# A change to a kernel

A Trainium2 kernel in raw Bass. Each change is traced through the code before it is run; then its result is given, and at the end why.

## The inputs

From the reference program:

~~~python
D_MODEL = 1024
BATCH = 1
SEQ = 2048
DEPTH = 1
SSM_HEADS = 16
SSM_HEAD_DIM = 64
SSM_INNER = SSM_HEADS * SSM_HEAD_DIM
SSM_GROUPS = 4
SSM_HEADS_PER_GROUP = SSM_HEADS // SSM_GROUPS
SSM_STATE = 128
SSM_CONV = 4
SSM_CHUNK = 128
SSM_CONV_DIM = SSM_INNER + 2 * SSM_GROUPS * SSM_STATE
ATTN_HEAD_DIM = 64
ATTN_SLOTS = 8
ATTN_PATTERNS = ((128, 1), (512, 4), (2048, 16))
ATTN_GROUPS = len(ATTN_PATTERNS)
ATTN_Q_WIDTH = ATTN_GROUPS * ATTN_SLOTS * ATTN_HEAD_DIM
ATTN_KV_WIDTH = ATTN_SLOTS * ATTN_HEAD_DIM
ATTN_BLOCK = 128
SC_WIDTH = 512
SC_CONV = 3
N_BRANCH = 3
NORM_EPS = 1e-6
SPLITS = (
    SSM_INNER,
    SSM_CONV_DIM,
    SSM_HEADS,
    ATTN_Q_WIDTH,
    ATTN_KV_WIDTH,
    ATTN_KV_WIDTH,
    ATTN_KV_WIDTH,
    SC_WIDTH,
    SC_WIDTH,
    SC_WIDTH,
    SC_WIDTH,
    N_BRANCH * D_MODEL,
)
IN_WIDTH = sum(SPLITS)
SPLIT_OFFSETS = tuple(int(o) for o in np.cumsum(SPLITS)[:-1])
kernel_name = "hybrid_ssd_dilated_attn_shortconv"
def setup_inputs(seed: int = 0) -> dict:
    key = jax.random.key(seed)
    ks = jax.random.split(key, 16)
    def nrm(k, shape, scale):
        return jax.random.normal(k, shape, jnp.float32) * scale
    x = nrm(ks[0], (BATCH, SEQ, D_MODEL), 1.0)
    norm_pre = 1.0 + nrm(ks[1], (DEPTH, D_MODEL), 0.05)
    norm_post = 1.0 + nrm(ks[2], (DEPTH, D_MODEL), 0.05)
    w_in = nrm(ks[3], (DEPTH, D_MODEL, IN_WIDTH), D_MODEL ** -0.5)
    ssm_conv_w = nrm(ks[4], (DEPTH, SSM_CONV, SSM_CONV_DIM), SSM_CONV ** -0.5)
    ssm_conv_b = nrm(ks[5], (DEPTH, SSM_CONV_DIM), 0.01)
    dt0 = jnp.exp(jax.random.uniform(ks[6], (DEPTH, SSM_HEADS), jnp.float32,
                                     math.log(1e-3), math.log(1e-1)))
    dt_bias = dt0 + jnp.log(-jnp.expm1(-dt0))
    a_log = jnp.log(jax.random.uniform(ks[7], (DEPTH, SSM_HEADS), jnp.float32, 1.0, 16.0))
    d_skip = 1.0 + nrm(ks[8], (DEPTH, SSM_HEADS), 0.05)
    ssm_norm = 1.0 + nrm(ks[9], (DEPTH, SSM_INNER), 0.05)
    sc_conv_w = nrm(ks[10], (DEPTH, SC_CONV, SC_WIDTH), SC_CONV ** -0.5)
    p_ssm = nrm(ks[11], (DEPTH, SSM_INNER, D_MODEL), SSM_INNER ** -0.5)
    p_attn = nrm(ks[12], (DEPTH, ATTN_KV_WIDTH, D_MODEL), ATTN_KV_WIDTH ** -0.5)
    p_sc = nrm(ks[13], (DEPTH, SC_WIDTH, D_MODEL), SC_WIDTH ** -0.5)
    w_out = nrm(ks[14], (DEPTH, D_MODEL, D_MODEL), D_MODEL ** -0.5)
    return {"x": x, "norm_pre": norm_pre, "norm_post": norm_post, "w_in": w_in,
            "ssm_conv_w": ssm_conv_w, "ssm_conv_b": ssm_conv_b, "dt_bias": dt_bias,
            "a_log": a_log, "d_skip": d_skip, "ssm_norm": ssm_norm, "sc_conv_w": sc_conv_w,
            "p_ssm": p_ssm, "p_attn": p_attn, "p_sc": p_sc, "w_out": w_out}
def setup_inputs(seed=0):
    import zlib
    import numpy as np
    out = dict(_drawn_inputs(seed))
    spreads = {}
    factors = {'ssm_conv_b': 6.037, 'd_skip': 9.164}
    for name, (base, spread) in spreads.items():
        noise = np.random.default_rng([zlib.crc32(name.encode()), seed]).standard_normal(out[name].shape)
        drawn = base * np.exp(spread * noise) if base else spread * noise
        out[name] = __import__('jax').numpy.asarray(drawn.astype(out[name].dtype))
    for name, factor in factors.items():
        out[name] = (out[name] * factor).astype(out[name].dtype)
    return out
~~~

## The kernel

This version passes the check below. Parts that the changes do not touch are left out, as marked.

~~~python
import itertools
from contextlib import ExitStack
import concourse.bass as bass
from concourse import mybir
F32 = mybir.dt.float32
F32R = mybir.dt.float32r
ALU = mybir.AluOpType
ACT = mybir.ActivationFunctionType
P = 128
SEQ, DM = 2048, 1024
KC = DM // P
TILES = SEQ // P
# ... lines 13 to 16 left out
HALF = SEQ // 2
# ... lines 18 to 81 left out
    first = {"z": C_Z, "xbc": C_XBC, "q": C_Q, "k": C_Q + 3 * KV, "v": C_Q + 4 * KV, "g": C_G, "gates": C_MERGE}[kind]
# ... lines 83 to 100 left out
def projection_stage(nc, w, d, kept, wt, v, v_all, ident, eps, spare, keep, last_stored):
    BPREP, TSTEP, DT, CHAIN = 1, 9, (41, 44), 46
    with ExitStack() as stack:
# ... lines 104 to 195 left out
        with nc.Block() as block:
            @block.sync
            def _(sp):
# ... lines 199 to 203 left out
                def store_set(u):
# ... lines 205 to 215 left out
                    elif kind == "v":
# ... lines 217 to 221 left out
                    elif kind == "sc":
# ... lines 223 to 335 left out
            def _(pool):
# ... lines 337 to 342 left out
                def lo(u, k):
                    pool.wait_ge(hi_made, PRODUCTS * (u - 1) + k + 1)
                    tt(w_lo[:, k], weight(u, k), w_hi[:, k], ALU.subtract).then_inc(w_made, 1)
                def add_sums(u):
# ... lines 347 to 350 left out
                    tt(sums[:, 1], sums[:, 0], a11, ALU.subtract).then_inc(sums_made, 1)
                    tt(sums[:, 2], a21, a11, ALU.subtract).then_inc(sums_made, 1)
                    pool.wait_ge(sums_made, 4 * u + 2)
                    tt(sums[:, 3], a12, sums[:, 1], ALU.subtract).then_inc(sums_made, 1)
                def first_set():
                    a11, a12, a21, a22 = (raw[m][:, 4 * k:4 * k + 4].rearrange("p c n -> p (c n)")
                                          for m in range(2) for k in range(2))
                    def split(k):
                        pool.tensor_copy(w_hi[:, k], weight(0, k)).then_inc(first_hi, 1)
                        pool.wait_ge(first_hi, k + 1)
                        tt(w_lo[:, k], weight(0, k), w_hi[:, k], ALU.subtract).then_inc(w_made, 1)
# ... lines 362 to 366 left out
                    tt(sums[:, 1], sums[:, 0], a11, ALU.subtract).then_inc(sums_made, 1)
# ... lines 368 to 370 left out
                    tt(sums[:, 2], a21, a11, ALU.subtract).then_inc(sums_made, 1)
# ... lines 372 to 374 left out
                    tt(sums[:, 3], a12, sums[:, 1], ALU.subtract).then_inc(sums_made, 1)
# ... lines 376 to 379 left out
                    tt(op_flat(5, 1), b_raw[B22], op_flat(5, 0), ALU.subtract).then_inc(op_ready[5], 1)
# ... lines 381 to 398 left out
                tt(flat_lo, raw[1].rearrange("p c n -> p (c n)"), flat_hi, ALU.subtract).then_inc(unit_made, 1)
# ... lines 400 to 495 left out
            def _(act):
# ... lines 497 to 543 left out
                def finish(u, m):
# ... lines 545 to 549 left out
                    elif kind == "v":
# ... lines 551 to 553 left out
                    elif kind == "xbc":
# ... lines 555 to 557 left out
                    elif kind == "sc" and i % 2 and m == 0:
# ... lines 559 to 624 left out
            def _(dve):
# ... lines 626 to 633 left out
                def lo_of(k, of, use):
                    dve.wait_ge(op_hi[k], use)
                    tt(op_flat(k, 1), of, op_flat(k, 0).bitcast(F32), ALU.subtract).then_inc(op_ready[k], 1)
# ... lines 637 to 650 left out
                for c in range(4):
                    stt(part(B11, c), acc[:, c], w_pre[:, c:c + 1], part(B11, c), ALU.mult, ALU.subtract).then_inc(t_made, 1)
                for c in range(4):
                    dve.wait_ge(ev_act, 5 + c)
                    dve.wait_ge(t_made, c + 1)
                    stt(acc[:, CV + c], acc[:, CV + c], w_pre[:, CV + c:CV + c + 1], part(B11, c), ALU.mult, ALU.subtract
                        ).then_inc(t_made, 1)
                dve.wait_ge(t2_hi, 4)
                tt(op_flat(1, 1), t2_raw, op_flat(1, 0).bitcast(F32), ALU.subtract).then_inc(op_ready[1], 1)
                dve.wait_ge(ev_act, 12)
                tt(b_raw[B12], b_raw[B12], b_raw[B22], ALU.subtract).then_inc(t_made, 1)
# ... lines 662 to 665 left out
                tt(b_raw[B21], b_raw[B21], t2_raw, ALU.subtract).then_inc(t_made, 1)
# ... lines 667 to 687 left out
                def finish(u):
# ... lines 689 to 693 left out
                    elif kind == "sc" and i % 2 == 0:
# ... lines 695 to 710 left out
                    elif kind == "sc":
# ... lines 712 to 718 left out
                for u in range(NSETS):
# ... lines 720 to 732 left out
                    if TSTEP <= u < TSTEP + 4:
# ... lines 734 to 736 left out
                        tt(part(B11), part(B12), part(B11), ALU.subtract).then_inc(tb_made, 1)
                        tt(part(B12), part(B12), part(B22), ALU.subtract).then_inc(tb_made, 1)
                        dve.wait_ge(tb_made, 4 * c + 2)
                        tt(part(B22), part(B22), part(B11), ALU.subtract).then_inc(tb_made, 1)
                        dve.wait_ge(tb_made, 4 * c + 3)
                        tt(part(B21), part(B21), part(B22), ALU.subtract).then_inc(tb_made, 1)
# ... lines 743 to 771 left out
                    elif (kind, i) == ("xbc", 0):
# ... lines 773 to 777 left out
                    if u == 2:
# ... lines 779 to 784 left out
                        tt(dt_w[:, :KC, HEADS:], dt_raw[:], dt_w[:, :KC, :HEADS].bitcast(F32), ALU.subtract
                           ).then_inc(dtw_made, 1)
                        dve.wait_ge(dtw_made, 3)
                        tt(dt_w[:, KC:, HEADS:], dt_sum[:], dt_w[:, KC:, :HEADS].bitcast(F32), ALU.subtract
# ... lines 789 to 838 left out
                    if u == NSETS - 1:
                        dve.wait_ge(b12_hi, 1)
                        tt(op_flat(1, 1), op_flat(1, 1).bitcast(F32), op_flat(1, 0).bitcast(F32), ALU.subtract
                           ).then_inc(b12_made, 1)
                    if u == CHAIN + 1:
# ... lines 844 to 846 left out
                        tt(t0, ps_last, v["cs"], ALU.subtract).then_inc(chain_dve, 1)
# ... lines 848 to 853 left out
def ssd_gates_stage(nc, w, d, h, wt, v, ident, eps, spare, keep, first):
    PAIRS, UNITS, ITEMS = TILES // 2, 3 * DM // P, 6
# ... lines 856 to 859 left out
    with ExitStack() as stack:
# ... lines 861 to 912 left out
        with nc.Block() as block:
# ... lines 914 to 965 left out
            def _(pool):
                def split(u, slot):
# ... lines 968 to 971 left out
                    pool.tensor_tensor(w_lo[:, slot], raw[:, 0], w_hi[:, slot], ALU.subtract).then_inc(w_made, 1)
                def chunks(i, last):
                    for k in range(2):
# ... lines 975 to 990 left out
                        elif not last:
# ... lines 992 to 1141 left out
            def _(dve):
# ... lines 1143 to 1147 left out
                dve.tensor_tensor(w_lo[:, 1], raw[:, 0], w_hi[:, 1].bitcast(F32), ALU.subtract).then_inc(w_made, 1)
# ... lines 1149 to 1194 left out
def load_first_block(sp, w, d, raw, y_lo, loaded, part):
    if part < 2:
        for c in range(4 * part, 4 * part + 4):
            sp.dma_start(y_lo[c].bitcast(F32), d["y_ssm"][c, :, :HALF]).then_inc(loaded, 16)
# ... lines 1199 to 1208 left out
FIRST_Y, FIRST_W, W_AHEAD, W_SPLIT = 4, 12, 5, 3
# ... lines 1210 to 1212 left out
def attention_stage(nc, w, d, ident, raw, y_lo, work, spare, first, split, att_all, handed, att_stored):
# ... lines 1214 to 1225 left out
    with ExitStack() as stack:
# ... lines 1227 to 1267 left out
        def evacuate(eng, rows, copy, duo):
# ... lines 1269 to 1274 left out
            elif width(g, b + 1) == 2 * P:
# ... lines 1276 to 1280 left out
        with nc.Block() as block:
            @block.sync
            def _(sp):
# ... lines 1284 to 1291 left out
                def load_v(pair, g):
# ... lines 1293 to 1300 left out
                    elif g == 1:
# ... lines 1302 to 1333 left out
                for i in range(PAIRS):
                    for g in range(3):
# ... lines 1336 to 1339 left out
                        if g == 0 and i + 1 < PAIRS:
# ... lines 1341 to 1344 left out
                            load_first_block(sp, w, d, raw, y_lo, next_loaded, i)
# ... lines 1346 to 1349 left out
            def _(pool):
# ... lines 1351 to 1364 left out
                pool.tensor_tensor(next_w_lo, raw[:, :FIRST_W], next_w_hi.bitcast(F32), ALU.subtract).then_inc(handed["w"], 1)
                for c in range(FIRST_Y):
                    pool.wait_ge(handed["y_hi"], c + 1)
                    pool.tensor_tensor(y_lo[c], y_lo[c].bitcast(F32), first_y_hi(spare, c).bitcast(F32), ALU.subtract
# ... lines 1369 to 1430 left out
            def _(act):
# ... lines 1432 to 1440 left out
                for x in range(QUADS + 1):
                    for half in range(2):
                        if x:
                            evacuate(act, 0, copy, 2 * x - 2 + half)
                        if x < QUADS:
                            exponential(4 * x + 2 * half)
                            exponential(4 * x + 2 * half + 1)
                    if x == W_AT:
                        act.wait_ge(next_loaded, 160)
                        copy(next_w_hi, raw[:, :FIRST_W]).then_inc(handed["w_hi"], 1)
                    if x in y_at:
                        c = y_at[x]
                        act.wait_ge(s_made, NS * (PAIRS - 1) + NB * (c // 2 + 1))
                        copy(first_y_hi(spare, c), y_lo[c].bitcast(F32)).then_inc(handed["y_hi"], 1)
            @block.vector
            def _(dve):
                for g in range(3):
                    dve.sem_inc(stored[g], 16 * stores[g])
                flat = lambda ap: ap.rearrange("p a k -> p (a k)")
                bands = [flat(band_runs[:]), flat(band[:]), flat(band[:])]
                def mask(j):
                    pair, (g, b) = j // NS, steps[j % NS]
                    if b == 0:
                        dve.wait_ge(stored[g], 16 * stores[g] * (pair + 1))
                    if j >= 4:
                        dve.wait_ge(exped, j - 3)
                    dve.wait_ge(s_made, j // 2 * 2 + 2)
                    n = width(g, b)
                    for sl in range(2):
                        last = dve.tensor_tensor_reduce(
                            out=scores[:, j % 4, sl, 2 * P - n:], in0=score_of(j, sl)[:, 2 * P - n:],
                            in1=bands[g][:, 2 * P - n:], scale=-HDIM ** -0.5, scalar=-NEG, op0=ALU.add, op1=ALU.min,
                            accum_out=att[g][:, b, 2 * OUT_W + sl:2 * OUT_W + sl + 1])
                    last.then_inc(masked, 1)
                def take(duo):
                    _, g, b = place(duo)
                    dve.wait_ge(o_made, duo + 1)
                    dve.tensor_copy(att[g][:, b:b + 2, :2 * OUT_W].rearrange("p b (s q) -> p b s q", q=OUT_W),
                                    ps_o[:, duo % 2].rearrange("p (b s) q -> p b s q", s=2)[:, :, :, :OUT_W]
                                    ).then_inc(o_taken, 1)
                dve.wait_ge(band_turn, 5)
                for x in range(QUADS + 2):
                    if x < QUADS:
                        mask(4 * x)
                        mask(4 * x + 1)
                    if 1 <= x <= QUADS:
                        evacuate(dve, 1, dve.tensor_copy, 2 * x - 2)
                    if x < QUADS:
                        mask(4 * x + 2)
                        mask(4 * x + 3)
                    if x >= 2:
                        take(2 * x - 4)
# ... lines 1493 to 1499 stand in the diff
    NM, UNITS, LATE, FULL, SECOND, SSM_N = DM // P, 20, 4, 8, 12, 8
    with ExitStack() as stack:
        s = Scope(nc, stack)
        y_hi_of_rest, y_lo_of_rest = s.sb("b_yhi", [P, 12, HALF], F32R), s.sb("b_ylo", [P, 8, HALF], F32R)
        y_hi = [first_y_hi(spare, c) for c in range(FIRST_Y)] + [y_hi_of_rest[:, c] for c in range(12)]
        w_hi, w_lo = (x[:].rearrange("p k (c n) -> p k c n", n=P) for x in split_keys)
        att = att_all[:, :N_ATT].rearrange("p (t g a q) -> p t g a q", t=2, g=3, q=PAIR + 4)
        g_t = att_all[:, N_ATT:N_ATT + N_GT].rearrange("p (q t) -> p q t", t=2 * P)
        flat = work[:].rearrange("p k t -> p (k t)")
        gate = flat[:, :3 * HALF].rearrange("p (b t) -> p b t", b=3)
        total = [flat[:, 3 * HALF:], total_odd[:]]
        top = s.sb("b_top", [P, 2, SLOTS])
        low = s.sb("b_low", [P, 2, 3, SLOTS])
        ex = s.sb("b_ex", [P, 2, 3, SLOTS])
        den = s.sb("b_den", [P, 2, SLOTS])
        ps = s.ps("b_ps", [P, KV // P, 2 * P])
        y_lo = y_lo_of_ssd + [y_lo_of_rest[:, c] for c in range(8)]
        y_raw = [lo.bitcast(F32) for lo in y_lo]
        sc_raw = {FIRST_SC + c: first_sc(work, c) for c in range(4)}
        ow_hi, ow_raw, m_raw, m_hi, m_lo = output_buffers(raw, work, spare, split_keys, att_all)
        att_loaded, g_loaded, low_made, ex_made, step, ex_scaled, part_made, part2_made, o_half, o_made, ya_hi_made = (
            s.sem("b_" + n) for n in ("att_loaded", "g_loaded", "low_r", "ex_r", "step", "exs_r", "part_r", "part2_r",
                                      "ohalf_r", "o_r", "yahi_r"))
        y_loaded = s.sems("b_y_loaded", 8)
        gate_loaded, gate_made, acc_made = (s.sems("b_" + n, 3) for n in ("gate_loaded", "gate_r", "acc_r"))
        partial_loaded, raw_loaded = s.sems("b_partial_loaded", 2), handed["raw_loaded"]
        w_hi_made, w_made, y_hi_made, y0_made = (handed[n] for n in ("w_hi", "w", "y_hi", "y0"))
        y1_made, share_made = s.sem("b_y1_r"), s.sem("b_share_r")
        w_first_hi, w_first_made = s.sem("b_wfirst_hi"), s.sem("b_wfirst_r")
        turned = s.sem("b_turned")
        gated = s.sem("b_gated")
        ya_made = s.sem("b_ya_r")
        y_stored = s.sem("b_y_stored")
        summed = s.sem("b_summed")
        acc_taken = s.sems("b_acc_taken", 3)
        late_loaded = s.sems("b_late_loaded", 4)
        o1_half, o1_made = s.sem("b_o1half_r"), s.sem("b_o1_r")
        def halves(t, g):
            return att[:, t, g, :, 1:1 + PAIR].rearrange("p a (s q) -> p a s q", q=HDIM)
        def share(t, g):
            return ex[:, t, g].rearrange("p (a s) -> p a s", s=2).unsqueeze(3).to_broadcast([P, SLOTS // 2, 2, HDIM])
        def chunks_of(u):
            return slice(0, 12) if u < LATE else slice(12, 16) if u < FULL else slice(0, 16)
        def raw_of(u, at):
            turn = 4 * (u - LATE + 1) % 16 if LATE <= u < FULL else 0
            return raw[:, turn - 4:turn] if turn else raw[:, at]
        def lanes(u, k):
            return [(0, 0), (1, 1)] if u < LATE else [(k, 2)] if u < FULL else [(0, 0), (1, 1), (2, 2)]
        def raw_count(u, part):
# ... lines 1549 to 1551 left out
        with nc.Block() as block:
            @block.sync
            def _(sp):
                def load_weights(first, u, branches=None):
                    m = u - (0 if first == 0 else LATE if first < SECOND else SECOND)
                    for br, (_, p, at, n) in enumerate(BRANCHES):
                        if branches is not None and br not in branches:
                            continue
                        if chunks_of(first).start <= at < chunks_of(first).stop:
                            sp.wait_ge(w_made, LATE if first == LATE else LATE + 2 + br if branches is not None else u)
                            to = raw_of(u if first == LATE else 0, slice(at, at + n))
                            sp.dma_start(to, w[p][0, :, bass.ds(m * P, P)].rearrange("(c p) n -> p c n", p=P)
                                         ).then_inc(late_loaded[u - LATE] if first == LATE else raw_loaded[at > 0], 16)
                def load_gate(lane, br, m, half):
                    block_of = (0, 2, 1)[br]
                    sp.dma_start(gate[:, lane], d["gates"][bass.ds(NM * block_of + m, 1), :, half * HALF:(half + 1) * HALF
                                                           ].rearrange("o p t -> p (o t)")).then_inc(gate_loaded[lane], 16)
                def load_y(br):
                    y, _, at, n = BRANCHES[br]
                    for c in range(n):
                        sp.dma_start(y_raw[at + c], d[y][c, :, HALF:]).then_inc(y_loaded[(at + c) // 2], 16)
                def total_of(m, half):
                    return d["merged"][bass.ds(m, 1), :, half * HALF:(half + 1) * HALF].rearrange("o p t -> p (o t)")
                def load_att(pair):
                    if pair:
                        sp.wait_ge(o_made, pair)
                        sp.wait_ge(o1_made, pair)
                    for g in (0, 2, 1):
                        if g == 1:
                            sp.wait_ge(turned, pair + 1)
                        sp.dma_start(att[:, :, g].rearrange("p t a q -> p t (a q)"),
                                     d["att"][g, pair * 2 * P:(pair + 1) * 2 * P].rearrange("(t p) a q -> p t (a q)", p=P)
                                     ).then_inc(att_loaded, 16)
                def load_late(u):
                    k = u % 2
                    sp.wait_ge(summed, max(u, LATE + 1))
                    load_gate(k, 2, u - LATE, 0)
                    sp.wait_ge(stored[k], 16 * (u // 2) + 16)
                    sp.dma_start(total[k], total_of(u - LATE, 0)).then_inc(partial_loaded[k], 16)
                for g, stores in enumerate((1, PATTERNS[1][1], 1)):
                    sp.wait_ge(att_stored[g], 16 * stores * (SLOTS // 2 + 1))
                load_att(0)
                for u in range(SECOND):
                    k = u % 2
                    merging = u < LATE or u >= FULL
                    pair = u if u < LATE else u - LATE
                    m = u if u < LATE else u - LATE
                    if u == LATE:
                        load_late(u)
                    if LATE <= u < FULL - 1:
                        load_late(u + 1)
                    for lane, br in lanes(u, k) if merging else ():
                        if u == 0:
                            sp.wait_ge(y0_made, FIRST_SC + lane + 1)
                        sp.wait_ge(summed, u + 1 if u < LATE else max(9, 2 * u - (7 if lane == 2 else 8)))
                        load_gate(lane, br, m, 0)
                    if merging:
                        if u < LATE:
                            sp.wait_ge(ya_made, pair + 1)
                        else:
                            sp.wait_ge(ya_made, LATE + 1)
                            sp.wait_ge(y_stored, 16 * (u - FULL) + 16)
                        sp.dma_start(g_t, d["g"][:, :, pair * 2 * P:(pair + 1) * 2 * P].rearrange("b p t -> p b t")
                                     ).then_inc(g_loaded, 16)
                    ahead = {LATE - 2: range(LATE, FULL), LATE - 1: (), LATE: (), LATE + 1: (), LATE + 2: ()}
                    if u in (LATE, LATE + 1):
                        load_weights(FULL, FULL, (0,) if u == LATE else (1, 2))
                    for v in ahead.get(u, (u + 2,)):
                        load_weights(next(x for x in (SECOND, FULL, LATE, 0) if v >= x), v)
                    if u == SECOND - 1:
                        sp.wait_ge(acc_made[0], SECOND - 2)
                        load_y(0)
                    if u >= FULL:
                        sp.wait_ge(gated, pair + 2)
                        sp.dma_start(d["y_attn"][:, :, pair * 2 * P:(pair + 1) * 2 * P].rearrange("b p t -> p b t"), g_t
                                     ).then_inc(y_stored, 16)
                    if u < LATE:
                        load_att(u + 1)
                    elif FULL <= u < SECOND - 1:
                        load_att(pair + 1)
                    elif u == SECOND - 1:
                        sp.wait_ge(acc_made[1], SECOND - 2)
                        load_y(1)
                        sp.wait_ge(acc_made[2], SECOND - FULL)
                        sp.wait_ge(y_stored, 16 * 4 + 16)
                        load_y(2)
                    sp.wait_ge(summed, u + 2 if u < FULL else 2 * u - 5)
                    sp.dma_start(total_of(m, 0), total[k]).then_inc(stored[k], 16)
                def second_half(i, last):
                    for k in range(2):
                        u = SECOND + 2 * i + k
                        for lane, br in lanes(SECOND, k):
                            sp.wait_ge(summed, 2 * u - (7 if lane == 2 else 8))
                            load_gate(lane, br, 2 * i + k, 1)
                        if not last:
                            load_weights(SECOND, u + 2)
                        elif k:
                            sp.wait_ge(w_made, UNITS)
                            for c in range(W_SPLIT, W_AHEAD):
                                sp.dma_start(ow_raw[c], w["w_out"][0, c * P:(c + 1) * P, :]).then_inc(out_ahead[1 + c], 16)
                            break
                        sp.wait_ge(summed, 2 * u - 5)
                        sp.dma_start(total_of(2 * i + k, 1), total[k]).then_inc(stored[k], 16)
                with sp.Fori(0, NM // 2 - 1) as i:
                    second_half(i, False)
                for k in range(2):
                    sp.wait_ge(stored[k], 16 * (SECOND // 2) + 16)
                sp.wait_ge(y_stored, 16 * (SECOND - FULL) + 16)
                sp.dma_start(g_t.rearrange("p q t -> p (q t)").rearrange("p (b n) -> p b n", n=P),
                             d["merged"][:, :, :P].rearrange("b p t -> p b t")).then_inc(out_ahead[0], 16)
                sp.wait_ge(turned, SECOND - FULL + LATE + 1)
                for c in range(W_SPLIT):
                    sp.dma_start(ow_raw[c], w["w_out"][0, c * P:(c + 1) * P, :]).then_inc(out_ahead[1 + c], 16)
                second_half(NM // 2 - 1, True)
            @block.gpsimd
            def _(pool):
                pool.sem_inc(ya_made, 1)
                pool.sem_inc(w_first_made, 1)
                tt = pool.tensor_tensor
                def split(u, k, at):
                    if at.start == 0:
                        first = slice(0, SSM_N)
                        pool.wait_ge(w_first_hi, whole_unit(u) + 1 if isinstance(u, int) else u - 3)
                        tt(w_lo[:, k, first], raw[:, first], w_hi[:, k, first].bitcast(F32), ALU.subtract
                           ).then_inc(w_first_made, 1)
                        at = slice(SSM_N, at.stop)
                    pool.wait_ge(w_hi_made, u + 1)
                    tt(w_lo[:, k, at], raw_of(u if at.start == 12 else 0, at), w_hi[:, k, at].bitcast(F32), ALU.subtract
                       ).then_inc(w_made, 1)
                def weigh(pair):
                    window = lambda g: halves(0, g)
                    pool.wait_ge(ex_scaled, pair + 1)
                    tt(halves(0, 2), halves(0, 2), share(0, 2), ALU.mult).then_inc(part2_made, 1)
                    pool.wait_ge(part_made, 2 * pair + 1)
                    tt(window(0), window(0), window(1), ALU.add).then_inc(o_half, 1)
                    pool.wait_ge(o_half, pair + 1)
                    pool.wait_ge(part2_made, pair + 1)
# ... lines 1689 to 1694 stand in the diff
                        at = slice(u * 2 * P, (u + 1) * 2 * P)
                        pool.wait_ge(ya_hi_made, u + 1)
                        tt(y_lo_of_rest[:, 4:, at], g_t, y_hi_of_rest[:, 8:, at].bitcast(F32), ALU.subtract
                           ).then_inc(ya_made, 1)
                split(SECOND + 1, 1, chunks_of(SECOND))
                with pool.Fori(SECOND // 2 + 1, UNITS // 2) as i:
                    for k in range(2):
                        split(2 * i + k, k, chunks_of(SECOND))
            @block.scalar
            def _(act):
                for k in range(2):
                    act.sem_inc(stored[k], 16)
                act.sem_inc(y_stored, 16)
                act.sem_inc(w_first_hi, 1)
                copy = lambda to, of: act.activation(to, of, ACT.Copy)
                def hi_of_y(chunks):
                    for c in chunks:
                        act.wait_ge(y_loaded[c // 2], 32)
                        copy(y_hi[c], y_raw[c]).then_inc(y_hi_made, 1)
                def split(u, k, at, raw_at):
                    if isinstance(u, int) and LATE <= u < FULL:
                        act.wait_ge(late_loaded[u - LATE], 16)
                    else:
                        act.wait_ge(raw_loaded[0], raw_at[0])
                    v = u - 2
                    if not isinstance(u, int) or v >= FULL:
                        act.wait_ge(acc_made[2], v - FULL + 1)
                    elif v >= LATE:
                        act.wait_ge(acc_made[v % 2], v // 2 + 3)
                    elif v >= 0:
                        act.wait_ge(acc_made[1], v + 1)
                    if at.start == 0:
                        first = slice(0, SSM_N)
                        copy(w_hi[:, k, first], raw[:, first]).then_inc(w_first_hi, 1)
                        act.wait_ge(raw_loaded[1], raw_at[1])
                        at = slice(SSM_N, at.stop)
                    copy(w_hi[:, k, at], raw_of(u if at.start == 12 else 0, at)).then_inc(w_hi_made, 1)
                def shares_of_windows(pair):
                    act.wait_ge(low_made, pair + 1)
                    act.activation(ex[:], low[:], ACT.Exp, scale=-1.0).then_inc(ex_made, 1)
                def scale_windows(pair):
                    act.wait_ge(ex_scaled, pair + 1)
                    for g in (1, 2):
                        for a in range(SLOTS // 2):
                            for h in range(2):
                                part = att[:, 1, g, a, 1 + h * HDIM:1 + (h + 1) * HDIM]
                                last = act.activation(part, part, ACT.Copy, scale=ex[:, 1, g, 2 * a + h:2 * a + h + 1])
                    last.then_inc(share_made, 1)
                def gates(u, use):
                    for lane, _ in use:
                        n = use_of(lane, u)
                        act.wait_ge(gate_loaded[lane], 16 * n + 16)
                        act.activation(gate[:, lane], gate[:, lane], ACT.Sigmoid).then_inc(gate_made[lane], 1)
                for c in range(FIRST_Y, SSM_N):
                    copy(y_hi[c], y_raw[c]).then_inc(y_hi_made, 1)
                for u in range(SECOND):
                    split(u + 1, (u + 1) % 2, chunks_of(u + 1), [raw_count(u + 1, part) for part in range(2)])
                    if u == 0:
                        act.wait_ge(handed["sc_loaded"], 64)
                        for c in sc_raw:
                            copy(y_hi[c], sc_raw[c]).then_inc(y_hi_made, 1)
                    if u < LATE or u > FULL:
                        shares_of_windows(u if u < LATE else u - LATE)
                        scale_windows(u if u < LATE else u - LATE)
                    elif u == FULL - 1:
                        shares_of_windows(LATE)
                    gates(u, lanes(u, u % 2))
                    if u == FULL - 1:
                        scale_windows(LATE)
                act.wait_ge(acc_made[0], SECOND - 2)
                hi_of_y(range(SSM_N))
                act.wait_ge(acc_made[1], SECOND - 2)
                hi_of_y(range(SSM_N, 12))
                act.wait_ge(acc_made[2], SECOND - FULL)
                hi_of_y(range(12, 16))
                with act.Fori(0, NM // 2 - 1) as i:
                    for k in range(2):
                        u = SECOND + 2 * i + k
                        split(u + 1, 1 - k, chunks_of(SECOND), [16 * u - 48, 32 * u - 144])
                        gates(u, lanes(SECOND, k))
                split(UNITS - 1, 1, chunks_of(SECOND), [raw_count(UNITS - 1, part) for part in range(2)])
                for u in range(UNITS - 2, UNITS):
                    gates(u, lanes(SECOND, 0))
                act.wait_ge(out_ahead[0], 16)
                act.wait_ge(acc_made[0], UNITS - 2)
                copy(m_hi[:, 0], m_raw[0]).then_inc(parts["m_hi"], 1)
                for c in range(W_SPLIT):
                    act.wait_ge(out_ahead[1 + c], 16)
                    copy(ow_hi[c], ow_raw[c]).then_inc(parts["w_hi"], 1)
            @block.tensor
            def _(pe):
                pe.sem_inc(turned, 1)
                def products(u, k, first):
                    if first != LATE:
                        pe.wait_ge(w_first_made, u + 1 if first < LATE else u - 3)
                    for lane, br in lanes(first, k):
                        _, _, at, n = BRANCHES[br]
                        if at:
                            pe.wait_ge(w_made, u + 1)
                        pe.wait_ge(acc_taken[lane], use_of(lane, u, first) + 1)
# ... lines 1795 to 1802 stand in the diff
                            pe.matmul(to, w_hi[:, k, c], y_hi[c][:, span], start=c == at, stop=False)
                            pe.matmul(to, w_hi[:, k, c], y_lo[c][:, span], start=False, stop=False)
                            last = pe.matmul(to, w_lo[:, k, c], y_hi[c][:, span], start=False, stop=c == at + n - 1)
                        last.then_inc(acc_made[lane], 1)
                        if first in (0, FULL) and lane == 1:
                            pair = u if first == 0 else u - LATE
                            pe.wait_ge(o_made, pair + 1)
                            pe.wait_ge(o1_made, pair + 1)
                            pe.wait_ge(gated, pair + 1)
                            for q in range(KV // P):
                                for x in range(2):
                                    last = pe.transpose(ps[:, q, x * P:(x + 1) * P], att[:, x, 1, q, 1:1 + PAIR], ident[:])
                            last.then_inc(turned, 1)
                for first, end in ((0, LATE), (LATE, FULL), (FULL, SECOND), (SECOND, UNITS)):
                    with pe.Fori(0, (end - first) // 2) as i:
                        for k in range(2):
                            products(first + 2 * i + k, k, first)
            @block.vector
            def _(dve):
                dve.sem_inc(gated, 1)
                dve.sem_inc(summed, 1)
                for lane in range(3):
                    dve.sem_inc(acc_taken[lane], 1)
                tt = dve.tensor_tensor
                def weigh(pair):
                    of = lambda g, at: att[:, :, g, :, 2 * OUT_W + at:2 * OUT_W + at + 2]
                    sums = lambda t: att[:, t, :, :, 0:2 * OUT_W:2 * OUT_W - 1]
                    slots = lambda ap: ap.rearrange("p t (a s) -> p t a s", s=2)
                    windows = lambda ap: ap.rearrange("p g (a s) -> p g a s", s=2)
                    dve.wait_ge(att_loaded, 48 * (pair + 1))
                    tt(slots(top[:]), of(0, 0), of(1, 0), ALU.min).then_inc(step, 1)
                    dve.wait_ge(step, 5 * pair + 1)
                    tt(slots(top[:]), slots(top[:]), of(2, 0), ALU.min).then_inc(step, 1)
                    dve.wait_ge(step, 5 * pair + 2)
                    for t in range(2):
                        last = tt(windows(low[:, t]), att[:, t, :, :, 2 * OUT_W:2 * OUT_W + 2], windows(
                            top[:, t].unsqueeze(1).to_broadcast([P, 3, SLOTS])), ALU.subtract)
                    last.then_inc(low_made, 1)
                    dve.wait_ge(ex_made, pair + 1)
                    for t in range(2):
                        last = tt(windows(low[:, t]), windows(ex[:, t]), sums(t), ALU.mult)
                    last.then_inc(step, 1)
                    dve.wait_ge(step, 5 * pair + 3)
                    dve.tensor_reduce(den[:], low[:].rearrange("p t g s -> p t s g"), mybir.AxisListType.X, ALU.add
                                      ).then_inc(step, 1)
                    dve.wait_ge(step, 5 * pair + 4)
                    dve.reciprocal(den[:], den[:]).then_inc(step, 1)
                    dve.wait_ge(step, 5 * pair + 5)
                    tt(ex[:], ex[:], den[:].unsqueeze(2).to_broadcast([P, 2, 3, SLOTS]), ALU.mult).then_inc(ex_scaled, 1)
                def add_windows(pair):
                    dve.wait_ge(ex_scaled, pair + 1)
                    for t in range(2):
                        for g in range(2 - t):
                            last = tt(halves(t, g), halves(t, g), share(t, g), ALU.mult)
                        last.then_inc(part_made, 1)
                    window = lambda g: halves(1, g)
                    dve.wait_ge(part_made, 2 * pair + 2)
                    dve.wait_ge(share_made, pair + 1)
                    tt(window(0), window(0), window(1), ALU.add).then_inc(o1_half, 1)
                    dve.wait_ge(o1_half, pair + 1)
                    tt(halves(1, 1), window(0), window(2), ALU.add).then_inc(o1_made, 1)
                def gate_attention(pair):
                    dve.wait_ge(turned, pair + 2)
                    dve.wait_ge(g_loaded, 16 * (pair + 1))
                    tt(g_t, ps[:], g_t, ALU.mult).then_inc(gated, 1)
                    if pair < 4:
                        dve.wait_ge(gated, pair + 2)
                        dve.tensor_copy(y_hi_of_rest[:, 8:, pair * 2 * P:(pair + 1) * 2 * P], g_t).then_inc(ya_hi_made, 1)
                def gate_lane(lane, n):
                    dve.wait_ge(acc_made[lane], n + 1)
                    dve.wait_ge(gate_made[lane], n + 1)
                    tt(gate[:, lane], acc[:, lane], gate[:, lane], ALU.mult).then_inc(acc_taken[lane], 1)
                def add_first(n, k, use):
                    dve.wait_ge(stored[k], 16 * use + 16)
                    dve.wait_ge(acc_taken[0], n + 2)
                    dve.wait_ge(acc_taken[1], n + 2)
                    tt(total[k], gate[:, 0], gate[:, 1], ALU.add).then_inc(summed, 1)
                def add_attention(k, lane, n):
                    dve.wait_ge(acc_taken[lane], n + 2)
                    tt(total[k], total[k], gate[:, lane], ALU.add).then_inc(summed, 1)
                def lo_of_y(chunks, base, made):
                    for c in chunks:
                        dve.wait_ge(y_hi_made, base + c + 1)
                        tt(y_lo[c], y_raw[c] if base else sc_raw.get(c, y_raw[c]), y_hi[c].bitcast(F32), ALU.subtract
                           ).then_inc(made, 1)
                for u in range(SECOND):
# ... lines 1889 to 1895 stand in the diff
                        add_windows(pair)
                    if not merging:
                        n = use_of(k, u)
                        if u == FULL - 1:
                            weigh(LATE)
                        gate_lane(k, n)
                        dve.wait_ge(partial_loaded[k], 16 * ((u - LATE) // 2 + 1))
                        add_attention(k, k, n)
                        continue
                    gate_lane(0, use_of(0, u))
                    gate_attention(pair)
                    gate_lane(1, use_of(1, u))
                    add_first(use_of(1, u), k, u // 2)
                    if u == SECOND - 1:
                        lo_of_y(range(SSM_N), 12, y1_made)
                    if u >= FULL:
                        gate_lane(2, use_of(2, u))
                        dve.wait_ge(summed, 2 * u - 6)
                        add_attention(k, 2, use_of(2, u))
                lo_of_y(range(SSM_N, 16), 12, y1_made)
                def second_unit(i, k):
                    u = SECOND + 2 * i + k
                    for lane in range(2):
                        gate_lane(lane, use_of(lane, u))
                    add_first(use_of(1, u), k, SECOND // 2 + i)
                    gate_lane(2, use_of(2, u))
                    dve.wait_ge(summed, 2 * u - 6)
                    add_attention(k, 2, use_of(2, u))
                def lo_of_w(c):
                    dve.wait_ge(parts["w_hi"], c + 1)
                    tt(y_lo[c], ow_raw[c], ow_hi[c].bitcast(F32), ALU.subtract).then_inc(parts["w"], 1)
                with dve.Fori(0, NM // 2 - 1) as i:
                    for k in range(2):
                        second_unit(i, k)
                second_unit(NM // 2 - 1, 0)
                u = UNITS - 1
                gate_lane(0, use_of(0, u))
                dve.wait_ge(parts["m_hi"], 1)
                tt(m_lo[:, 0], m_raw[0], m_hi[:, 0].bitcast(F32), ALU.subtract).then_inc(parts["m"], 1)
                lo_of_w(0)
                gate_lane(1, use_of(1, u))
                add_first(use_of(1, u), 1, UNITS // 2 - 1)
                for c in range(1, W_SPLIT):
                    lo_of_w(c)
def use_of(lane, u, first=None):
    first = first if first is not None else u if isinstance(u, int) else 12
    return u if first < 4 else 4 + (u - 4) // 2 if first < 8 else u - 8 if lane == 2 else u - 2
def output_buffers(raw, work, spare, split, att_all):
    w_hi = [split[c // 4][:].rearrange("p k (c n) -> p (k c) n", n=DM)[:, c % 4] for c in range(KC)]
# ... lines 1945 to 1950 left out
def output_stage(nc, w, d, out, eps, raw, y_lo, work, spare, split, att_all, total_odd, b_acc, total_stored, out_ahead,
                 parts):
    with ExitStack() as stack:
        s = Scope(nc, stack)
        w_hi, w_raw, m_raw, m_hi, m_lo = output_buffers(raw, work, spare, split, att_all)
        w_lo = y_lo
# ... lines 1957 to 1972 left out
        with nc.Block() as block:
# ... lines 1974 to 2048 left out
            def _(dve):
# ... lines 2050 to 2052 left out
                def lo(c, k):
                    dve.wait_ge(m_hi_made, c + 1)
                    dve.tensor_tensor(m_lo[:, k], m_raw[k], m_hi[:, k].bitcast(F32), ALU.subtract).then_inc(m_made, 1)
# ... lines 2056 to 2068 left out
                for c in range(W_SPLIT, KC):
                    dve.wait_ge(w_hi_made, c + 1)
                    dve.tensor_tensor(w_lo[c], w_raw[c], w_hi[c].bitcast(F32), ALU.subtract).then_inc(w_made, 1)
# ... lines 2072 to 2079 left out
def build(nc, w, out):
# ... lines 2081 to 2090 left out
    with ExitStack() as stack:
# ... lines 2092 to 2097 left out
        first = {n: s.sem("first_" + n + "_loaded") for n in ("k", "q0", "q1")}
# ... lines 2099 to 2111 left out
        with ExitStack() as inner:
            k = Scope(nc, inner)
            raw = k.sb("b_raw", [P, 16, P])
            y_lo = k.sb("b_ylo_ssd", [P, 8, HALF], F32R)
            y_lo = [y_lo[:, c] for c in range(8)]
            split = [k.sb("key_hi", [P, 2, SEQ], F32R), k.sb("key_lo", [P, 2, SEQ], F32R)]
            att_all = k.sb("att_all", [P, 2 * TILES * (PAIR + 4)])
            handed = {n: k.sem("handed_" + n) for n in ("w_hi", "w", "y_hi", "y0", "sc_loaded")}
# ... lines 2120 to 2123 left out
            attention_stage(nc, w, d, ident, raw, y_lo, work, spare, first, split, att_all, handed, att_stored)
            acc = k.ps("b_acc", [P, 3, HALF])
            parts = {n: k.sem("first_parts_" + n) for n in ("m_hi", "m", "w_hi", "w")}
            merge_branches_stage(nc, w, d, ident, raw, y_lo, work, spare, split, att_all, total_odd, acc, handed,
                                 att_stored, stored, out_ahead, parts)
            output_stage(nc, w, d, out, eps, raw, y_lo, work, spare, split, att_all, total_odd, acc, stored, out_ahead,
# ... lines 2130 to 2142 left out
~~~

## The check

Each version is built for the chip and then run in the instruction-level simulator with its race detector on. The run must end, and the outputs must be finite and agree with the reference within bounds. A version can fail by a data race, a semaphore race, a deadlock, NaN or inf, wrong values, a read of memory that it has not written, or a refusal by the build. The simulator fills memory that was never written with NaN and refuses most reads of bytes that still belong to an earlier tile.

## Change 1, to the kernel above

~~~diff
--- before.py
+++ after.py
@@ -1493,7 +1493,7 @@
                         take(2 * x - 3)
                     if 1 <= x <= QUADS:
                         evacuate(dve, 1, dve.tensor_copy, 2 * x - 1)
-FIRST_SC = 8
+FIRST_SC, POOL_SC = 8, 10
 BRANCHES = [("y_ssm", "p_ssm", 0, 8), ("y_sc", "p_sc", 8, 4), ("y_attn", "p_attn", 12, 4)]
 def merge_branches_stage(nc, w, d, ident, raw, y_lo_of_ssd, work, spare, split_keys, att_all, total_odd, acc,
                          handed, att_stored, stored, out_ahead, parts):
@@ -1689,6 +1689,10 @@
                     tt(halves(0, 1), window(0), window(2), ALU.add).then_inc(o_made, 1)
                 for u in range(SECOND):
                     split(u + 1, (u + 1) % 2, chunks_of(u + 1))
+                    if u == 0:
+                        for c in range(POOL_SC, 12):
+                            pool.wait_ge(y_hi_made, c + 1)
+                            tt(y_lo[c], sc_raw[c], y_hi[c].bitcast(F32), ALU.subtract).then_inc(ya_made, 1)
                     if u < LATE or u >= FULL:
                         weigh(u if u < LATE else u - LATE)
                     if u < LATE:
@@ -1795,8 +1799,10 @@
                         steps = [(c, t) for c in range(at, at + n) for t in range(2)]
                         for c, t in sorted(steps, key=lambda x: x[1]) if first == LATE else steps:
                             if first == LATE and c == at:
-                                pe.wait_ge(ya_made, 2 * t + 3)
-                            if first in (0, SECOND) and t == 0:
+                                pe.wait_ge(ya_made, 2 * t + 3 + 12 - POOL_SC)
+                            if first == 0 and t == 0 and POOL_SC <= c < 12:
+                                pe.wait_ge(ya_made, c - POOL_SC + 2)
+                            elif first in (0, SECOND) and t == 0:
                                 pe.wait_ge(y1_made if first else y0_made, c + 1)
                             span = slice(t * BANK, (t + 1) * BANK)
                             to = acc[:, lane, span]
@@ -1889,7 +1895,7 @@
                     k = u % 2
                     merging, pair = u < LATE or u >= FULL, u if u < LATE else u - LATE
                     if u == 0:
-                        lo_of_y(range(FIRST_Y, 12), 0, y0_made)
+                        lo_of_y(range(FIRST_Y, POOL_SC), 0, y0_made)
                     if merging:
                         if u != FULL:
                             weigh(pair)
~~~

### Trace

1. The diff, hunk by hunk.
 - Constants: `POOL_SC = 8, 10` adds a name; `FIRST_SC` stays 8.
 - Pool, `u == 0`: after `split(1, ...)`, two new `tt(y_lo[c], sc_raw[c], y_hi[c]...)` for c = 10, 11. Each waits `y_hi_made` and increments `ya_made`.
 - PE, LATE phase: the `ya_made` wait goes from `2t+3` to `2t+5`.
 - PE, `first == 0`: chunks 10 and 11 wait `ya_made` >= 2 and 3 instead of `y0_made` >= 11 and 12.
 - DVE, `u == 0`: `lo_of_y` covers 4..9 instead of 4..11, so `y0_made` gets six increments here instead of eight.

2. Legality of the new Pool instructions. `sc_raw` is made for FIRST_SC + 0..3, so keys 10 and 11 exist. The operands are slices of `work`, `y_hi_of_rest` and `y_lo_of_rest`, all SBUF; Pool never touches PSUM here. The bitcast form matches Pool's `y_lo_of_rest` subtraction. No space is added.

3. Are the inputs ready? ACT increments `y_hi_made` for chunks 4..7, then for 8..11 after `act.wait_ge(handed["sc_loaded"], 64)`. With four from the attention stage, chunk c is count c+1. Pool waits 11 and 12, which are the right copies, and the raw bytes were loaded before those copies.

4. Can the `y0_made` waits still be met? The first `FIRST_Y` = 4 increments come from attention; the printed Pool loop there subtracts the four chunks, though the line naming its semaphore is left out. DVE brings it to 10. SP waits `FIRST_SC + lane + 1` = 9 and 10 for lanes 0 and 1. PE waits c+1 for c = 0..9, at most 10. Chunks 10 and 11 take the new branch. Nothing printed waits for 11 or 12 on `y0_made`. In the SECOND phase every chunk falls to the `elif` and uses `y1_made`.

5. Does the new placement close a cycle? Pool's `split(1)` needs ACT's `split(1)`. ACT then makes the sc high parts without needing DVE or Pool's new output. Pool's two subtractions follow, and PE lane 1 of unit 0 can run. DVE's `weigh(0)` needs ACT's exponential, which follows the same ACT copies. No edge goes from the new Pool instructions back to PE's unit 0 result, so no cycle appears.

6. Is anything overwriting `sc_raw[10]` or `sc_raw[11]` while Pool reads? The body of `first_sc` is not printed. The gate waits suggest one HALF per chunk, with chunk 11 where `total[0]` lies. DVE writes `total[0]` in `add_first` only after `acc_taken[1]` >= 2, which follows `acc_made[1]` >= 1. PE reaches that only past its wait `ya_made` >= 3, the increment of Pool's chunk 11 instruction. Chunk 10, if under gate lane 2, is safe because that lane is first loaded at FULL.

7. The counts of `ya_made` now. Pool starts with `pool.sem_inc(ya_made, 1)`: 1. Chunk 10 gives 2, chunk 11 gives 3. The attention low parts for u = 0, 1, 2, 3 give 4, 5, 6, 7. Before, those four gave 2, 3, 4, 5. Each waiter on this semaphore has to be tested against the shift of two.
 - PE LATE, t = 0: waits 5, reached after pair 1, so columns 0..511 are done. At t = 1 it waits 7, after pair 3. Both are right.
 - PE first phase: 2 and 3 match chunks 10 and 11.
 - SP, u >= FULL: waits `LATE + 1` = 5 where the final value is 7. LATE products with their wait for 7 have run before `summed` reaches the FULL gate counts, so this is ordered another way.
 - SP, u < LATE: `sp.wait_ge(ya_made, pair + 1)` is not touched by the diff.

8. What does that last wait protect? It precedes the DMA into `g_t` for `pair`. Pool reads `g_t` in `tt(y_lo_of_rest[:, 4:, at], g_t, ...)`. Formerly pair 1's wait for 2 meant that Pool's pair 0 read had completed. Now 2 is reached by the chunk 10 subtraction, before Pool's `weigh(0)` and before the pair 0 read of `g_t`. That read raises the count to 4. For pair 0 the wait for 1 is harmless, since the buffer has no earlier use in this loop.

9. Does another wait order SP's pair 1 load after Pool's read? Follow SP through u = 0 and into u = 1.
 - `load_weights(0, 2)` waits `w_made` >= 2, which is Pool's `split(1)`, earlier than the read.
 - `load_att(1)` waits `o_made` >= 1 and `o1_made` >= 1. Pool's `o_made` comes from `weigh(0)`, again earlier. `turned` >= 2 is PE's pair 0 transposes, which need `o_made` and `gated` >= 1 only.
 - `summed` >= 2 at the end of u = 0 and before `load_gate` at u = 1. DVE's `add_first(0)` follows `gate_attention(0)`, whose copy from `g_t` raises `ya_hi_made`. DVE then does `gate_lane(1)` and `add_first`, with waits on `acc_made`, `gate_made`, `stored` and `acc_taken`. None of these depends on Pool's low part instruction.
 - `gated` is waited on by SP only for u >= FULL.
 So nothing reaches back to Pool's pair 0 `g_t` read.

10. Could program order help? Pool's read starts after `ya_hi_made` >= 1, and SP's DMA starts after DVE's later `summed` increment. Those are two branches from one DVE instruction; being usually earlier is not an order. DMA ordering gives no help either: the Trainium skill's architecture overview says engines run in parallel and synchronize only through semaphores, and calls unsynced access to the same memory a hazard. The pair 1 DMA writes all of `g_t` while Pool's `g_t` operand may still be streaming.

11. A middle and a last trip. Pair 2 waits for 3, already met before any attention low part. `o_made` >= 2, from Pool's `weigh(1)`, covers pair 0's read but not pair 1's. Pair 3 waits for 4, which is pair 0's increment; `load_att(3)` waits `o_made` >= 3 and reaches past pair 1's read, but pair 2's stays uncovered. The same hole exists on each of pairs 1, 2 and 3.

12. Is it a semaphore race? All `ya_made` increments come from Pool's in-order stream, so each wait's increment is fixed. It is merely the wrong one for SP. The unordered pair is a DMA write against a Pool read of the same SBUF bytes.

13. Weighing. No hang and no illegal operand was found. Wrong low parts would need the DMA to win, and even then they only correct the high parts. The missing order exists on every schedule, starting at SP's pair 1 load of `g_t` against Pool's pair 0 subtraction, so the race detector should report it. The forecast is a data race.

Verdict before the run: it fails with a data race (chance of passing: 4 in 100).

### Result

The version failed with a data race.

~~~text
RaceCondition: Single-core race (core 0)
WRITE(att_all) without proper synchronization with prior op READ(att_all) which is Pool instruction #986, but this WRITE is only synchronized with Pool instructions through #985. The current op is SDMA packets on HWDGE queue of SP (qSPDynamicHW) engines 0,1,2,3,4,5,6,7,8,9,10,11,12,13,14,15 (#585 on engine 0).
Prior Instruction I-22443 :  PL TensorTensor wait:S[b_yahi_r]>=1 out=[dt.float32r@b_ylo_set+4096:[[8192, 128], [1024, 4], [1, 256]]] in=[dt.float32@att_all_set+3168:[[4224, 128], [1, 1024]], dt.float32@b_yhi_set+8192:[[12288, 128], [1024, 4], [1, 256]]] op=AluOpType.subtract  update:S[b_ya_r]++1
Current Instruction I-22080 :  SP DMACopy wait:S[b_ya_r]>=2 out=[dt.float32@att_all_set+3168:[[4224, 128], [256, 4], [1, 256]]] in=[dt.float32@s_g_set+256:[[2048, 128], [262144, 4], [1, 256]]] queue=qSPDynamicHW mode=Copy oob_is_err=True cce_op=AluOpType.bypass single_packet=False ant_dge_precooked=True  update:S[b_g_loaded]+=16
~~~

## Why change 1 failed

Another version passed the same check. Against the failing version:

~~~diff
--- before.py
+++ after.py
@@ -1607,9 +1607,9 @@
                         load_gate(lane, br, m, 0)
                     if merging:
                         if u < LATE:
-                            sp.wait_ge(ya_made, pair + 1)
+                            sp.wait_ge(ya_made, pair + 1 + (12 - POOL_SC if pair else 0))
                         else:
-                            sp.wait_ge(ya_made, LATE + 1)
+                            sp.wait_ge(ya_made, LATE + 1 + 12 - POOL_SC)
                             sp.wait_ge(y_stored, 16 * (u - FULL) + 16)
                         sp.dma_start(g_t, d["g"][:, :, pair * 2 * P:(pair + 1) * 2 * P].rearrange("b p t -> p b t")
                                      ).then_inc(g_loaded, 16)
~~~

The message pairs Pool's pair 0 subtraction, which reads `g_t` (`wait:S[b_yahi_r]>=1`, `update:S[b_ya_r]++1`), with SP's load of pair 1's `g` into the same bytes, `att_all_set+3168`. The source offset `s_g_set+256` is 1 × 2P, and the wait is `S[b_ya_r]>=2`.

`ya_made` starts at 1. In the old order Pool's pair 0 subtraction raised it to 2, so `sp.wait_ge(ya_made, pair + 1)` held the load back. The change puts the chunk 10 and 11 subtractions first. They make it 2 and 3, and the pair 0 subtraction makes it 4. The wait for 2 is now met before `weigh(0)`.

The last order left is likely `load_att(1)` waiting `o_made` >= 1. That comes from the Pool instruction just before the read, which fits "through #985" against #986.

The repair's `pair + 1 + (12 - POOL_SC if pair else 0)` gives 4, 5 and 6 for pairs 1 to 3, each after the preceding pair's read. This is a cure. Its `LATE + 1 + 12 - POOL_SC` gives 7 on a path that PE's LATE waits and `summed` already ordered.

A chip could be harmed (not run). The code has no order here, and the Trainium skill's architecture overview says engines synchronize only through semaphores and calls unsynced access to the same memory a hazard.

The trace in hindsight. Steps 7 and 8 decided it: the recount of `ya_made` as 1, 2, 3, then 4 to 7, set against SP's unchanged wait. Step 9 closed the other routes.

Step 9 has a false detail: the transposes "need `o_made` and `gated` >= 1 only". PE also waits `o1_made` >= 1 and is queued behind the unit 0 products. Neither leads to Pool's read.

Step 13 says wrong low parts "only correct the high parts". If the load won, the low part would be pair 1's freshly loaded `g` minus pair 0's high part, which is as large as the data.

Step 6 rested on the left-out body of `first_sc`. The result confirms step 9's conclusion: nothing else orders the pair 1 load. It does not confirm the holes step 11 traced for pairs 2 and 3.

To carry over. When a change adds increments to an existing semaphore ahead of the old ones, list every wait on it on all engines and recompute which instruction each threshold now stands for, above all waits that guard the reuse of a buffer.
